# Transformer stack: attention, dense feed-forward, convolution module, mixture of experts

A Trainium2 kernel in raw Bass, and a series of changes to it. Each change is traced through the code, then its result is given.

Each engine runs its own instruction stream, and semaphores alone order the streams. Weight panels arrive by DMA into a ring of seven `raw` slots; the scalar engine rounds each into `w_hi`, the vector engine forms the remainder `w_lo`, both in rings of three, and the tensor engine adds three passes per product in PSUM. `hi_ready`, `lo_ready` and `panel_used` count panels and so guard the slots. Layer norms run on the vector engine, with the GpSimd engine raising variances to the power -0.5 and computing one channel tile of the depthwise convolution. The expert block is a hardware loop that gathers tokens by one-hot matmuls, runs `swiglu`, and scatters the results back.

## The inputs

The reference program's inputs, by name, type and shape:

~~~text
x: float32 [1, 256, 1024]
attn_w_qkv: float32 [1, 1024, 1536]
attn_sink: float32 [1, 16]
attn_w_o: float32 [1, 1024, 1024]
conv_pw1_w: float32 [1, 1024, 2048]
conv_pw1_b: float32 [1, 2048]
conv_dw_w: float32 [1, 31, 1024]
conv_dw_b: float32 [1, 1024]
conv_norm_g: float32 [1, 1024]
conv_norm_b: float32 [1, 1024]
conv_pw2_w: float32 [1, 1024, 1024]
conv_pw2_b: float32 [1, 1024]
ffn_w_gate: float32 [1, 1024, 3584]
ffn_w_up: float32 [1, 1024, 3584]
ffn_w_down: float32 [1, 3584, 1024]
moe_router: float32 [1, 1024, 8]
moe_w_gate: float32 [1, 8, 1024, 3584]
moe_w_up: float32 [1, 8, 1024, 3584]
moe_w_down: float32 [1, 8, 3584, 1024]
ln_mix_g: float32 [2, 1024]
ln_mix_b: float32 [2, 1024]
ln_ffn_g: float32 [2, 1024]
ln_ffn_b: float32 [2, 1024]
~~~

## The kernel

This version passes the check below. Parts that the changes do not touch are left out, as marked.

~~~python
from contextlib import ExitStack
import concourse.bass as bass
from concourse import mybir
import numpy as np
P = 128
D = 1024
T = 256
TT = T // P
KT = D // P
HEADS, KV, HD = 16, 4, 64
PAIRS = HEADS // 2
QT = PAIRS + KV // 2
TAPS, HALF_TAPS = 31, 15
FF = 3584
FB = FF // 512
EXPERTS = 8
BANK = 512
PANEL = 2048
RAW, SPLIT = 7, 3
PER_FFN = 6 * FB
LN_EPS = 1e-5
ALPHA = 4.0 ** 0.25
DVE_EARLY, DVE_LATE, POOL_TILE, PE_TILES = (0, 1, 2), (4,), 3, (5, 6, 7)
TAP_GROUP = 4
N_QKV = 0
N_WO = N_QKV + 6
N_FFN = N_WO + 4
N_PW1 = N_FFN + PER_FFN
N_PW2 = N_PW1 + 8
N_MOE = N_PW2 + 4
C_ID, C_TRI, C_ONE, C_IOTA = 0, 128, 256, 384
C_MASK = C_IOTA + 256
C_COS = C_MASK + 512
C_SIN = C_COS + TT * 32
C_NSIN = C_SIN + TT * 32
C_END = C_NSIN + TT * 32
def build(nc, x, attn_w_qkv, attn_sink, attn_w_o, conv_pw1_w, conv_pw1_b, conv_dw_w, conv_dw_b,
# ... lines 38 to 42 left out
    ALU, ACT, AX = mybir.AluOpType, mybir.ActivationFunctionType, mybir.AxisListType
    ctx = ExitStack()
    def sb(name, shape, dt=fp32, where=ctx):
        return where.enter_context(nc.sbuf_tensor(name, shape, dt))
    def sem(name):
        return ctx.enter_context(nc.semaphore(name))
    with ctx:
# ... lines 50 to 52 left out
        X = sb("X", [P, TT, D])
# ... lines 54 to 63 left out
        psum = ctx.enter_context(nc.psum_tensor("psum", [P, 8, BANK], fp32))
# ... lines 65 to 178 left out
        def number_of(n0, per, e):
            return n0 if e is None else e * per + n0
        def number(n0, e):
            return number_of(n0, PER_FFN, e)
        def landed_at(n0, e):
            if n0 < N_MOE:
                return 16 * dmas_before[n0]
            return number_of(16 * (seen[n0 % RAW] + 1 + (n0 - N_MOE) // RAW), 16 * PER_FFN // RAW, e)
        def wide(w, half, c):
            return w[half * 512:half * 512 + 512, c * 512:c * 512 + 512].rearrange("(k p) n -> p k n", p=P)
        def tall(w, i):
            return w[i * 256:i * 256 + 256, :].rearrange("(k p) n -> p k n", p=P)
        def raw_as(n0, k):
            return raw[:, n0 % RAW, :].rearrange("p (k n) -> p k n", k=k)
        def ffn_panels():
            for j in range(FB):
                for kind in ("gate", "up"):
                    for half in range(2):
                        yield kind, j, half
                if j:
                    for half in range(2):
                        yield "down", j - 1, half
            for half in range(2):
                yield "down", FB - 1, half
        FFN_AT = {what: k for k, what in enumerate(ffn_panels())}
        G_B, U_B, Y_B = (0, 1), (2, 3), ((4, 5), (6, 7))
        XT_BANK = (4, 4, 0, 4)
        def gather_bank(turn, i):
            return 2 * i if isinstance(turn, int) else (0, 0, 2, 2)[i]
        def bank(i, a=0, b=BANK):
            return psum[:, i, a:b]
        def heads_view(ap):
            return ap.rearrange("p (h s d) -> p h s d", s=2, d=HD // 2)
        def rope_table(col, tt, n):
            t = consts[:, col + tt * 32:col + tt * 32 + 32]
            return t.unsqueeze(1).unsqueeze(1).broadcast_to([P, n, 2, 32]) if col == C_COS else \
                t.unsqueeze(1).broadcast_to([P, n, 32])
# ... lines 216 to 218 left out
            def load(n0, e, dst_src):
                if n0 >= RAW:
                    sp.wait_ge(lo_ready, number(n0 - RAW + 1, e))
                for dst, src in dst_src:
                    sp.dma_start(dst, src).then_inc(landed[n0 % RAW], 16)
            def load_ffn(first, e, w_gate, w_up, w_down):
                for k, (kind, j, half) in enumerate(ffn_panels()):
                    if kind == "down":
                        src, dst = tall(w_down, 2 * j + half), raw_as(first + k, 2)
                    else:
                        src, dst = wide(w_gate if kind == "gate" else w_up, half, j), raw_as(first + k, 4)
                    load(first + k, e, [(dst, src)])
# ... lines 231 to 262 left out
        def _(pool):
            pool.dma_start(sink[:, :], attn_sink[0].partition_broadcast(P)).then_inc(sink_in, 16)
            def load_norm(i, g, b):
                if i:
                    pool.wait_ge(x_ready, 4 * i)
                pool.dma_start(ln_gb[:, 0, :], g.partition_broadcast(P)).then_inc(gb_in, 16)
                pool.dma_start(ln_gb[:, 1, :], b.partition_broadcast(P)).then_inc(gb_in, 16)
            load_norm(0, ln_mix_g[0], ln_mix_b[0])
            nc.gpsimd.memset(minus_half[:, :], -0.5).then_inc(half_set, 1)
            for c in range(3):
                for tt in range(TT):
# ... lines 274 to 279 left out
                    else:
                        a = a.rearrange("p (b g d) -> p b g d", b=2, d=HD)
                        b = b.rearrange("p (b g d) -> p b g d", b=2, d=HD)
                        o = roped[:, tt, 4 * c:4 * c + 4, :].rearrange("p g (b d) -> p b g d", b=2)
                    nc.gpsimd.tensor_tensor(o, a, b, ALU.add).then_inc(rope_added, 1)
            def root(i):
                pool.wait_ge(half_set, 1)
                for tt in range(TT):
                    pool.wait_ge(var_ready, 2 * i + tt + 1)
                    nc.gpsimd.tensor_tensor(rstd[:, tt:tt + 1], var_eps[:, tt:tt + 1],
                                            minus_half[:, tt:tt + 1], ALU.pow).then_inc(rstd_ready, 1)
            root(0)
            load_norm(1, ln_ffn_g[0], ln_ffn_b[0])
            nc.gpsimd.memset(glu[:, :, :], 0.0).then_inc(pads_zero, 1)
            nc.gpsimd.memset(tap_rows[:, :], 0.0).then_inc(pads_zero, 1)
            nc.gpsimd.memset(mean_w[:, :], 1.0 / D).then_inc(pads_zero, 1)
            pool.wait_ge(pads_zero, 2)
            pool.dma_start(tap_rows[0:TAPS, :], conv_dw_w[0]).then_inc(conv_in, 16)
# ... lines 298 to 304 left out
            pool.wait_ge(xT_psum, 12)
            nc.gpsimd.tensor_scalar(X[:, :, :], X[:, :, :], ALPHA, None, ALU.mult).then_inc(x_scaled, 1)
            pool.wait_ge(x_scaled, 1)
            pool.wait_ge(conv_in, 96)
            for tt in range(TT):
                nc.gpsimd.tensor_tensor(X[:, tt, :], X[:, tt, :], pw2_b[:, :], ALU.add).then_inc(x_scaled, 1)
            m = POOL_TILE
            pool.wait_ge(taps_ready, 2)
            pool.wait_ge(glu_done, 4)
            nc.gpsimd.tensor_scalar(cv[:, m, :], glu[:, m, 0:T], taps[:, m, 0:1], conv_cols[:, 16 + m:17 + m],
                                    ALU.mult, ALU.add).then_inc(conv_pool, 1)
            with pool.Fori(1, TAPS) as tap:
                pool.wait_ge(conv_pool, tap)
                nc.gpsimd.tensor_tensor(pool_term[:, :], glu[:, m, bass.ds(tap, T)],
                                        taps[:, m, bass.ds(tap, 1)].broadcast_to([P, T]),
                                        ALU.mult).then_inc(pool_term_ready, 1)
                pool.wait_ge(pool_term_ready, tap)
                nc.gpsimd.tensor_tensor(cv[:, m, :], cv[:, m, :], pool_term[:, :], ALU.add).then_inc(conv_pool, 1)
            pool.wait_ge(cvar_ready, 1)
            nc.gpsimd.tensor_tensor(cv_rstd[:, :], cv_var[:, :], minus_half[:, :], ALU.pow).then_inc(crstd_ready, 1)
            root(2)
            load_norm(3, ln_ffn_g[1], ln_ffn_b[1])
            nc.gpsimd.memset(ye_hi[:, :, :].bitcast(fp32), 0.0).then_inc(ye_hi_ready, 1)
            nc.gpsimd.memset(ye_lo[:, :, :].bitcast(fp32), 0.0).then_inc(ye_lo_ready, 1)
            nc.gpsimd.memset(pickT[:, :, :].bitcast(fp32), 0.0).then_inc(pickT_ready, 1)
            nc.gpsimd.memset(slot[:, :, :], -1.0).then_inc(moe_zero, 1)
            nc.gpsimd.memset(combine[:, :, :], 0.0).then_inc(moe_zero, 1)
            pool.wait_ge(logits_psum, 1)
            nc.gpsimd.memset(y_acc[:, :, :], 0.0).then_inc(y_added, 1)
            root(3)
        @block.scalar
        def _(act):
            def round_panel(n0, e=None):
                act.wait_ge(landed[n0 % RAW], landed_at(n0, e))
                if n0 >= SPLIT:
                    act.wait_ge(panel_used, number(n0 - SPLIT + 1, e))
                nc.scalar.activation(w_hi[:, n0 % SPLIT, :], raw[:, n0 % RAW, :], ACT.Copy).then_inc(hi_ready, 1)
            def round_xT(r):
                for b in range(4):
                    act.wait_ge(xT_psum, 4 * r + b + 1)
                    nc.scalar.activation(xT_hi[:, 2 * b:2 * b + 2, :].rearrange("p k t -> p (k t)"),
                                         bank(XT_BANK[r] + b),
                                         ACT.Copy).then_inc(xT_hi_ready, 1)
            round_xT(0)
            for n in range(6):
                round_panel(n)
            for tt in range(TT):
                act.wait_ge(rope_terms, 5 + tt)
                nc.scalar.activation(v[:, tt, :], bank(4 + tt, 256), ACT.Copy).then_inc(v_ready, 1)
            for n in range(N_WO, N_WO + 3):
                round_panel(n)
            for b in (0, 2, 4):
                act.wait_ge(qkT_psum, b + 1)
                nc.scalar.activation(qkT[:, 2 * b:2 * b + 2, :].rearrange("p k t -> p (k t)"), bank(b),
                                     ACT.Copy).then_inc(qkT_act, 1)
            for s in range(PAIRS + 2):
                if s < PAIRS:
# ... lines 362 to 369 left out
                if 1 <= s < PAIRS + 1:
# ... lines 371 to 374 left out
                    nc.scalar.activation(pT[:, j % 2, 0, :, :].rearrange("p k t -> p (k t)"), bank(4),
                                         ACT.Copy).then_inc(pT_act, 1)
                if s >= 2:
                    j = s - 2
                    act.wait_ge(o_psum, j + 1)
                    nc.scalar.activation(xT_hi[:, j, :], bank(6 + j % 2, 0, T), ACT.Copy).then_inc(o_hi, 1)
            round_panel(N_WO + 3)
            round_panel(N_FFN)
            round_xT(1)
            def swiglu(first, e, nt, q0):
                def q(j):
                    return number_of(q0 + j, FB, e)
                def panel(kind, j, half):
                    if e is None and kind == "gate" and j == 0 and half == 0:
                        return
                    round_panel(first + FFN_AT[kind, j, half], e)
                def round_hT(j):
                    act.wait_ge(hT_psum, q(j) + 1)
                    nc.scalar.activation(hT_hi[:, 0:nt].rearrange("p t k n -> p t (k n)"), psum[:, 2:2 + nt, :],
                                         ACT.Copy).then_inc(hT_hi_ready, 1)
                for j in range(FB):
# ... lines 396 to 406 left out
                    if e is not None and j == 1:
                        act.wait_ge(pickT_psum, e + 1)
                        nc.scalar.activation(pickT[:, :, :].rearrange("p s t -> p (s t)"), bank(4),
                                             ACT.Copy).then_inc(pickT_ready, 1)
                    if j:
                        panel("down", j - 1, 0)
# ... lines 413 to 420 left out
                if e is not None:
# ... lines 422 to 424 left out
                    copy_gathered(e + 1, 3)
                    act.wait_ge(panel_used, number(first + PER_FFN, e))
                    nc.scalar.activation(ye_hi[:, 0:nt, :].rearrange("p s (k n) -> p (s k) n", k=2),
                                         psum[:, 4:4 + 2 * nt, :], ACT.Copy).then_inc(ye_hi_ready, 1)
            def copy_gathered(turn, i):
                act.wait_ge(xg_psum, turn * 4 + (i + 1))
                nc.scalar.activation(xg_hi[:, 2 * i:2 * i + 2, :].rearrange("p k t -> p (k t)"),
                                     bank(gather_bank(turn, i)),
                                     ACT.Copy).then_inc(xg_hi_ready, 1)
            swiglu(N_FFN, None, TT, 0)
            round_panel(N_PW1)
            act.wait_ge(conv_colsT, 1)
            nc.scalar.activation(conv_cols[:, :], bank(0, 0, 40), ACT.Copy).then_inc(taps_ready, 1)
            nc.scalar.activation(taps[:, :, :].rearrange("p k t -> p (k t)"), bank(1, 0, KT * 32),
                                 ACT.Copy).then_inc(taps_ready, 1)
            round_panel(N_PW1 + 1)
            round_xT(2)
# ... lines 442 to 453 left out
            for t, m in enumerate(PE_TILES):
                def diagonal(i, tap, group):
                    if t or group is not None:
                        before = (32 * t if group is None else group * TAP_GROUP + 32 * t) + i + 1 - TAP_GROUP
                        act.wait_ge(diag_used, before)
                    nc.scalar.activation(diag[:, i, :], ident, ACT.Copy, scale=tap).then_inc(diag_ready, 1)
                for i in range(TAP_GROUP):
                    diagonal(i, taps[:, m, i:i + 1], None)
                with act.Fori(1, 32 // TAP_GROUP) as group:
                    for i in range(TAP_GROUP):
                        diagonal(i, taps[:, m, bass.ds(group * TAP_GROUP + i, 1)], group)
            for t, m in enumerate(PE_TILES):
                act.wait_ge(diag_used, 32 * (t + 1))
                nc.scalar.activation(cv[:, m, :], bank(t, 0, T), ACT.Identity,
                                     bias=conv_cols[:, 16 + m:17 + m]).then_inc(conv_act, 1)
            for i in range(2):
                act.wait_ge(centred, i + 1)
                nc.scalar.activation(cv_sq[:, 4 * i:4 * i + 4, :], cv[:, 4 * i:4 * i + 4, :],
                                     ACT.Square).then_inc(squared, 1)
            for n in range(N_PW2, N_PW2 + 3):
                round_panel(n)
            for i in range(2):
                act.wait_ge(scaled, i + 1)
                for m in range(4 * i, 4 * i + 4):
                    nc.scalar.activation(cv_sq[:, m, :], cv[:, m, :], ACT.Silu, scale=conv_cols[:, 24 + m:25 + m],
                                         bias=conv_cols[:, 32 + m:33 + m]).then_inc(act_out, 1)
                act.wait_ge(act_out, 4 * i + 4)
                nc.scalar.activation(xT_hi[:, 4 * i:4 * i + 4, :], cv_sq[:, 4 * i:4 * i + 4, :], ACT.Copy).then_inc(z_hi, 1)
            round_panel(N_PW2 + 3)
            round_panel(N_MOE)
            round_panel(N_MOE + 1)
            for b in (0, 2):
                act.wait_ge(xT_psum, 12 + b + 1)
                nc.scalar.activation(router_x[:, 2 * b:2 * b + 2, :].rearrange("p k t -> p (k t)"), bank(4 + b),
                                     ACT.Copy).then_inc(rx_act, 1)
            act.wait_ge(x_ready, 12)
            nc.scalar.activation(xT_hi[:, :, :].rearrange("p k t -> p (k t)"), X[:, :, :].rearrange("p t d -> p (t d)"),
                                 ACT.Copy).then_inc(x_hi_ready, 1)
            act.wait_ge(gate_arg_ready, 1)
            nc.scalar.activation(gate_exp[:, :], gate_arg[:, :], ACT.Exp).then_inc(gate_exp_ready, 1)
            act.wait_ge(moe_zero, 2)
            for i in range(4):
                copy_gathered(0, i)
            act.wait_ge(routed, 1)
            with act.Fori(0, EXPERTS) as e:
                both_tiles = act.value_load(two_tiles[0:1, bass.ds(e, 1)], min_val=0, max_val=1)
                with act.If(both_tiles > 0):
                    swiglu(N_MOE, e, TT, FB)
                with act.Else():
                    swiglu(N_MOE, e, 1, FB)
        @block.vector
        def _(dve):
            steps = [0]
            def step(ins):
                steps[0] += 1
                ins.then_inc(dve_done, 1)
                dve.wait_ge(dve_done, steps[0])
            def rest_panel(n0, e=None):
                dve.wait_ge(hi_ready, number(n0 + 1, e))
                if n0 >= SPLIT:
                    dve.wait_ge(panel_used, number(n0 - SPLIT + 1, e))
                nc.vector.tensor_tensor(w_lo[:, n0 % SPLIT, :], raw[:, n0 % RAW, :],
                                        w_hi[:, n0 % SPLIT, :].bitcast(fp32), ALU.subtract).then_inc(lo_ready, 1)
            def rest_xT(r):
                for b in range(4):
                    dve.wait_ge(xT_hi_ready, 4 * r + b + 1)
                    d = slice(2 * b, 2 * b + 2)
                    nc.vector.tensor_tensor(xT_lo[:, d, :].rearrange("p k t -> p (k t)"), bank(XT_BANK[r] + b),
                                            xT_hi[:, d, :].rearrange("p k t -> p (k t)").bitcast(fp32),
                                            ALU.subtract).then_inc(xT_lo_ready, 1)
# ... lines 524 to 527 left out
            for c in range(3):
                dve.wait_ge(panel_used, 2 * c + 2)
                for tt in range(TT):
                    i = 2 * c + tt
                    n = 4 if c == 2 else 8
                    src = heads_view(bank(2 * c + tt, 0, n * HD))
                    if i >= 2:
                        dve.wait_ge(rope_added, i - 1)
                    nc.vector.tensor_tensor(heads_view(rope_cos[:, i % 2, 0:n * HD]), src,
                                            rope_table(C_COS, tt, n), ALU.mult)
                    dst = heads_view(rope_sin[:, i % 2, 0:n * HD])
                    nc.vector.tensor_tensor(dst[:, :, 0, :], src[:, :, 1, :], rope_table(C_NSIN, tt, n), ALU.mult)
                    nc.vector.tensor_tensor(dst[:, :, 1, :], src[:, :, 0, :], rope_table(C_SIN, tt, n),
                                            ALU.mult).then_inc(rope_terms, 1)
            rest_panel(N_WO)
            for b in (1, 3):
                dve.wait_ge(qkT_psum, b + 1)
                nc.vector.tensor_copy(qkT[:, 2 * b:2 * b + 2, :].rearrange("p k t -> p (k t)"),
                                      bank(b)).then_inc(qkT_dve, 1)
            dve.wait_ge(sink_in, 16)
            step(nc.vector.tensor_scalar(neg_sink[:, :], sink[:, :], -1.0, None, ALU.mult))
            mask = consts[:, C_MASK:C_MASK + 512].unsqueeze(1).broadcast_to([P, 2, 512])
            for s in range(PAIRS + 3):
                if s < PAIRS:
                    k = s % 3
                    dve.wait_ge(scores, s + 1)
                    if s >= 3:
                        dve.wait_ge(pT_psum, s - 2)
                    for b in range(2):
                        nc.vector.scalar_tensor_tensor(
                            probs[:, k, 2 * b:2 * b + 2, :].rearrange("p q t -> p (q t)"), bank(2 * (s % 2) + b),
                            HD ** -0.5, mask[:, 0, :], ALU.mult, ALU.add).then_inc(masked, 1)
                    for b in range(2):
                        dve.wait_ge(masked, 2 * s + b + 1)
# ... lines 562 to 566 left out
                    step(nc.vector.scalar_tensor_tensor(by_head(neg_max), by_head(row_max), -1.0, sinks(neg_sink),
                                                        ALU.mult, ALU.min))
                    nc.vector.tensor_tensor(by_head(sink_arg), by_head(neg_max), sinks(sink), ALU.add).then_inc(maxed, 1)
                if s == 0:
                    rest_panel(N_WO + 1)
# ... lines 572 to 596 left out
            def layer_norm(i, mix, alpha, wait_tile):
                halves = [slice(512 * k, 512 * k + 512) for k in range(2)]
                dve.wait_ge(gb_in, 32 * (i + 1))
                for tt in range(TT):
                    wait_tile(tt)
                    for k, s in enumerate(halves):
                        nc.vector.scalar_tensor_tensor(X[:, tt, s], X[:, tt, s], alpha, mix(tt, k),
                                                       ALU.mult, ALU.add).then_inc(dve_done, 1)
                        steps[0] += 1
                    for k, s in enumerate(halves):
# ... lines 607 to 611 left out
                    nc.vector.tensor_scalar(var_eps[:, tt:tt + 1], mean_var[:, tt, 1:2], LN_EPS, None,
                                            ALU.add).then_inc(var_ready, 1)
                    for k, s in enumerate(halves):
                        nc.vector.scalar_tensor_tensor(X[:, tt, s], X[:, tt, s], mean_var[:, tt, 0:1],
                                                       ln_gb[:, 0, s], ALU.subtract, ALU.mult).then_inc(dve_done, 1)
                        steps[0] += 1
                    dve.wait_ge(rstd_ready, 2 * i + tt + 1)
                    for k, s in enumerate(halves):
                        dve.wait_ge(dve_done, steps[0] - 1 + k)
                        nc.vector.scalar_tensor_tensor(X[:, tt, s], X[:, tt, s], rstd[:, tt:tt + 1],
                                                       ln_gb[:, 1, s], ALU.mult, ALU.add).then_inc(x_ready, 1)
            def summed(i, panels):
                return lambda tt: dve.wait_ge(panel_used, panels) if tt else dve.wait_ge(tile_summed, i + 1)
            layer_norm(0, lambda tt, k: bank(2 * tt + k), ALPHA, summed(0, N_WO + 4))
            rest_xT(1)
            def swiglu(first, e, nt, q0):
                def q(j):
                    return number_of(q0 + j, FB, e)
                def panel(kind, j, half):
                    if e is None and kind == "gate" and j == 0 and half == 0:
                        return
                    rest_panel(first + FFN_AT[kind, j, half], e)
                def rest_hT(j):
                    dve.wait_ge(hT_hi_ready, q(j) + 1)
                    flat = lambda t: t[:, 0:nt].rearrange("p t k n -> p t (k n)")
                    nc.vector.tensor_tensor(flat(hT_lo), psum[:, 2:2 + nt, :], flat(hT_hi).bitcast(fp32),
                                            ALU.subtract).then_inc(hT_lo_ready, 1)
                for j in range(FB):
                    if j or e is None:
# ... lines 641 to 653 left out
                    if j:
                        panel("down", j - 1, 0)
                        panel("down", j - 1, 1)
                    dve.wait_ge(panel_used, number(first + FFN_AT["up", j, 1] + 1, e))
                    dve.wait_ge(silu_done, q(j) + 1)
                    if e is not None or j:
                        dve.wait_ge(hT_psum, q(j))
                    nc.vector.tensor_tensor(h[:, 0:nt, :], h_silu[:, 0:nt, :], psum[:, 2:2 + nt, :],
                                            ALU.mult).then_inc(h_ready, 1)
                if e is not None:
                    copy_gathered(e + 1, 0)
                panel("down", FB - 1, 0)
                rest_hT(FB - 1)
                if e is not None:
                    copy_gathered(e + 1, 1)
                panel("down", FB - 1, 1)
                if e is not None:
                    rest_panel(first + PER_FFN, e)
                    copy_gathered(e + 1, 2)
                    rest_panel(first + PER_FFN + 1, e)
                    copy_gathered(e + 1, 3)
                    dve.wait_ge(ye_hi_ready, e + 2)
                    rows = lambda t: t[:, 0:nt, :].rearrange("p s (k n) -> p (s k) n", k=2)
                    nc.vector.tensor_tensor(rows(ye_lo), psum[:, 4:4 + 2 * nt, :], rows(ye_hi).bitcast(fp32),
                                            ALU.subtract).then_inc(ye_lo_ready, 1)
            def copy_gathered(turn, i):
                dve.wait_ge(xg_psum, turn * 4 + (i + 1))
                nc.vector.tensor_copy(xg_lo[:, 2 * i:2 * i + 2, :].rearrange("p k t -> p (k t)"),
                                      bank(gather_bank(turn, i) + 1)).then_inc(xg_lo_ready, 1)
            def one_hot(e):
                for tt in range(TT):
                    last = nc.vector.tensor_scalar(pick[:, tt, :], consts[:, C_IOTA:C_IOTA + T], slot[:, tt, e], None,
                                                   ALU.is_equal)
                last.then_inc(pick_ready, 1)
            def add_scattered(e, tt):
                dve.wait_ge(scattered, e * 2 + (tt + 1))
                for k in range(2):
                    s = slice(512 * k, 512 * k + 512)
                    gate = combine[:, tt, e:e + 1] if e is EXPERTS else combine[:, tt, bass.ds(e, 1)]
                    dve.wait_ge(y_added, e * 4 + 1)
                    nc.vector.scalar_tensor_tensor(y_acc[:, tt, s], bank(4 + 2 * tt + k), gate, y_acc[:, tt, s],
                                                   ALU.mult, ALU.add).then_inc(y_added, 1)
            swiglu(N_FFN, None, TT, 0)
            rest_panel(N_PW1)
# ... lines 698 to 702 left out
            def gated(c):
                dve.wait_ge(panel_used, N_PW1 + 4 * c + 4)
                for m in range(4):
                    col = 4 * c + m
                    dve.wait_ge(sig_done, col + 1)
                    nc.vector.scalar_tensor_tensor(glu[:, col, HALF_TAPS:HALF_TAPS + T], bank(m, 0, T),
                                                   conv_cols[:, col:col + 1], sig[:, m, :], ALU.add,
                                                   ALU.mult).then_inc(glu_done, 1)
            def convolve(tiles, done, first_tap, taps_end):
                if first_tap == 0:
                    for m in tiles:
                        nc.vector.tensor_scalar(cv[:, m, :], glu[:, m, 0:T], taps[:, m, 0:1],
                                                conv_cols[:, 16 + m:17 + m], ALU.mult, ALU.add).then_inc(conv_dve, 1)
                with dve.Fori(max(first_tap, 1), taps_end) as tap:
                    for i, m in enumerate(tiles):
                        dve.wait_ge(conv_dve, tap * len(tiles) + (done + i + 1 - len(tiles)))
                        nc.vector.scalar_tensor_tensor(cv[:, m, :], glu[:, m, bass.ds(tap, T)],
                                                       taps[:, m, bass.ds(tap, 1)], cv[:, m, :], ALU.mult,
                                                       ALU.add).then_inc(conv_dve, 1)
            for n in range(N_PW1 + 2, N_PW1 + 5):
                rest_panel(n)
# ... lines 724 to 729 left out
            convolve(DVE_EARLY, 0, 4, 10)
            gated(1)
            convolve(DVE_EARLY, 0, 10, TAPS)
            dve.wait_ge(glu_done, 8)
            convolve(DVE_LATE, TAPS * len(DVE_EARLY), 0, TAPS)
            by_token = lambda b: bank(b, 0, T).unsqueeze(1).broadcast_to([P, KT // 2, T])
            halves = [slice(4 * i, 4 * i + 4) for i in range(2)]
            dve.wait_ge(mean_psum, 1)
            for m in halves:
                nc.vector.tensor_tensor(cv[:, m, :], cv[:, m, :], by_token(4), ALU.subtract).then_inc(centred, 1)
            rest_panel(N_PW2)
            dve.wait_ge(cvar_psum, 1)
            nc.vector.tensor_scalar(cv_var[:, :], psum[:, 5:8:2, 0], LN_EPS, None, ALU.add).then_inc(cvar_ready, 1)
            dve.wait_ge(crstd_ready, 1)
            for tt in range(TT):
                nc.vector.tensor_scalar(diag[:, tt, :], ident, cv_rstd[:, tt:tt + 1], None,
                                        ALU.mult).then_inc(crstd_diag, 1)
            dve.wait_ge(crstd_psum, 1)
            for m in halves:
                nc.vector.tensor_tensor(cv[:, m, :], cv[:, m, :], by_token(6), ALU.mult).then_inc(scaled, 1)
            rest_panel(N_PW2 + 1)
            for i, m in enumerate(halves):
                dve.wait_ge(z_hi, i + 1)
                nc.vector.tensor_tensor(xT_lo[:, m, :], cv_sq[:, m, :], xT_hi[:, m, :].bitcast(fp32),
                                        ALU.subtract).then_inc(z_lo, 1)
# ... lines 755 to 777 left out
            for tt in range(TT):
                step(nc.vector.tensor_scalar(chosen2[:, tt, :], iota8, top_idx_f[:, tt, 1:2], None, ALU.is_equal))
                step(nc.vector.scalar_tensor_tensor(chosen[:, tt, :], iota8, top_idx_f[:, tt, 0:1], chosen2[:, tt, :],
                                                    ALU.is_equal, ALU.add))
            dve.wait_ge(moe_zero, 2)
            nc.vector.memset(combine[:, :, 0:1], 0.0).then_inc(chosen_ready, 1)
            dve.wait_ge(gate_exp_ready, 1)
# ... lines 785 to 816 left out
        def _(pe):
            def three_passes(o, st, mv, start, stop):
                nc.tensor.matmul(o, st[0], mv[0], start=start, stop=False)
                nc.tensor.matmul(o, st[0], mv[1], start=False, stop=False)
                return nc.tensor.matmul(o, st[1], mv[0], start=False, stop=stop)
            def both(hi, lo, *at):
                return hi[at], lo[at]
            def panel(n0, a, b):
                return w_hi[:, n0 % SPLIT, a:b], w_lo[:, n0 % SPLIT, a:b]
            def wide_panel(n0, e, half, banks, lhs):
                pe.wait_ge(lo_ready, number(n0 + 1, e))
                for tt, b in enumerate(banks):
                    for kk in range(4):
                        last = three_passes(bank(b), lhs(4 * half + kk, tt), panel(n0, 512 * kk, 512 * kk + 512),
                                            half == 0 and kk == 0, half == 1 and kk == 3)
                return last.then_inc(panel_used, 1)
            def tall_tile(n0, tt, pair, lhs, start, stop):
                for kk in range(2):
                    for k, b in enumerate(pair):
                        at = D * kk + 512 * k
                        last = three_passes(bank(b), lhs(kk, tt), panel(n0, at, at + 512),
                                            start and kk == 0, stop and kk == 1)
                return last
            def tall_panel(n0, e, banks, lhs, start, stop=False):
                pe.wait_ge(lo_ready, number(n0 + 1, e))
                for tt, pair in enumerate(banks):
                    last = tall_tile(n0, tt, pair, lhs, start, stop)
                return last.then_inc(panel_used, 1)
            def last_tall_panels(n0, banks, lhs0, lhs1):
                for tt, pair in enumerate(banks):
                    if tt == 0:
                        pe.wait_ge(lo_ready, n0 + 1)
                    first = tall_tile(n0, tt, pair, lhs0, False, False)
                    if tt == 0:
                        pe.wait_ge(lo_ready, n0 + 2)
                        tall_tile(n0 + 1, tt, pair, lhs1, False, True).then_inc(tile_summed, 1)
                first.then_inc(panel_used, 1)
                tall_tile(n0 + 1, tt, pair, lhs1, False, True).then_inc(panel_used, 1)
            def x_cols(kt, tt):
                at = (slice(None), kt, slice(tt * P, tt * P + P))
                return xT_hi[at], xT_lo[at]
            def transpose_x(r):
                def put(kt, tt):
                    at = (kt % 2) * T + tt * P
                    return nc.tensor.transpose(bank(XT_BANK[r] + kt // 2, at, at + P), X[:, tt, kt * P:kt * P + P],
                                               ident)
# ... lines 863 to 876 left out
            def wait_xT(r, half):
                pe.wait_ge(xT_lo_ready, 4 * r + 2 + 2 * half)
# ... lines 879 to 938 left out
            def swiglu(first, e, nt, q0, lhs):
                gb, ub, yb = G_B[:nt], U_B[:nt], Y_B[:nt]
                def q(j):
                    return number_of(q0 + j, FB, e)
                def hidden(half):
                    return lambda kk, tt: (hT_hi[:, tt, 2 * half + kk, :], hT_lo[:, tt, 2 * half + kk, :])
                def down(j, half):
                    if half == 0:
                        pe.wait_ge(hT_lo_ready, q(j) + 1)
                    tall_panel(first + FFN_AT["down", j, half], e, yb, hidden(half), j == 0 and half == 0,
                               j == FB - 1 and half == 1)
                for j in range(FB):
                    last_block = e is not None and j == FB - 1
                    if e is not None or j:
                        pe.wait_ge(silu_done, q(j))
                    for half in range(2):
                        if e is None and j == 0:
                            wait_xT(1, half)
                        elif e is not None and j == 0:
                            pe.wait_ge(xg_hi_ready, e * 4 + (2 + 2 * half))
                            pe.wait_ge(xg_lo_ready, e * 4 + (2 + 2 * half))
                        wide_panel(first + FFN_AT["gate", j, half], e, half, gb, lhs)
                    if e is not None and j == 1:
                        pe.wait_ge(y_added, e * 4 + 3)
                        for st in range(TT):
                            for tt in range(TT):
                                last = nc.tensor.transpose(bank(4, st * T + tt * P, st * T + tt * P + P),
                                                           pick[:, tt, st * P:st * P + P].bitcast(fp32), ident)
                        last.then_inc(pickT_psum, 1)
                    if e is not None or j:
                        pe.wait_ge(hT_lo_ready, q(j))
                    for half in range(2):
                        wide_panel(first + FFN_AT["up", j, half], e, half, ub, lhs)
                    if e is not None and j == 1:
                        pe.wait_ge(pickT_ready, e + 2)
                        pe.wait_ge(y_added, e * 4 + 5)
                    if j:
                        down(j - 1, 0)
                        if last_block:
                            pe.wait_ge(silu_done, q(j) + 1)
                            gather(e + 1, 0)
                        down(j - 1, 1)
                    if e is not None and j == 0:
                        pe.wait_ge(ye_lo_ready, e + 1)
                        pe.wait_ge(pickT_ready, e + 1)
                        scatter()
                    pe.wait_ge(h_ready, q(j) + 1)
                    for tt in range(nt):
                        for kk in range(4):
                            last = nc.tensor.transpose(bank(ub[tt], kk * P, kk * P + P), h[:, tt, kk * P:kk * P + P],
                                                       ident)
                    last.then_inc(hT_psum, 1)
                if e is None:
                    pe.wait_ge(hT_lo_ready, FB)
                    last_tall_panels(first + PER_FFN - 2, yb, hidden(0), hidden(1))
                    return
                gather(e + 1, 1)
                down(FB - 1, 0)
                gather(e + 1, 2)
                down(FB - 1, 1)
                gather(e + 1, 3)
            def gather(turn, i):
                if isinstance(turn, int):
                    pe.wait_ge(pick_ready, 1)
                elif i:
                    pe.wait_ge(xg_hi_ready, turn * 4 + i)
                    pe.wait_ge(xg_lo_ready, turn * 4 + i)
                else:
                    pe.wait_ge(pick_ready, turn + 1)
                for b, part in enumerate((xT_hi, xT_lo)):
                    rows = part[:, :, :].rearrange("p k t -> p (k t)")
                    for kk in range(2):
                        for tt in range(TT):
                            at = tt * D + (2 * i + kk) * P
                            last = nc.tensor.matmul(bank(gather_bank(turn, i) + b, kk * T, kk * T + T),
                                                    rows[:, at:at + P], pick[:, tt, :],
                                                    start=tt == 0, stop=tt == 1)
                last.then_inc(xg_psum, 1)
            def scatter():
                for tt in range(TT):
                    for k in range(2):
                        for st in range(TT):
                            for part in (ye_hi, ye_lo):
                                last = nc.tensor.matmul(bank(4 + 2 * tt + k), pickT[:, st, tt * P:tt * P + P],
                                                        part[:, st, 512 * k:512 * k + 512],
                                                        start=st == 0 and part is ye_hi, stop=st == 1 and part is ye_lo)
                    last.then_inc(scattered, 1)
# ... lines 1026 to 1055 left out
            for t, m in enumerate(PE_TILES):
                for i in range(TAP_GROUP):
                    pe.wait_ge(diag_ready, 32 * t + i + 1)
                    nc.tensor.matmul(bank(t, 0, T), diag[:, i, :], glu[:, m, i:i + T], start=i == 0,
                                     stop=False, skip_group_check=True).then_inc(diag_used, 1)
                with pe.Fori(1, 32 // TAP_GROUP) as group:
                    for i in range(TAP_GROUP):
# ... lines 1063 to 1069 left out
                if m in PE_TILES:
                    pe.wait_ge(conv_act, PE_TILES.index(m) + 1)
                elif m == POOL_TILE:
                    pe.wait_ge(conv_pool, TAPS)
                else:
                    pe.wait_ge(conv_dve, TAPS * (len(DVE_EARLY) if m in DVE_EARLY else len(DVE_EARLY + DVE_LATE)))
                last = nc.tensor.matmul(bank(4, 0, T), mean_w[:, :], cv[:, m, :], start=k == 0, stop=k == KT - 1)
            last.then_inc(mean_psum, 1)
            for i in range(2):
                pe.wait_ge(squared, i + 1)
                for tt in range(TT):
                    for m in range(4 * i, 4 * i + 4):
                        last = nc.tensor.matmul(bank(5 + 2 * tt, 0, 1), cv_sq[:, m, tt * P:tt * P + P],
                                                mean_w[:, 0:1], start=m == 0, stop=m == KT - 1)
            last.then_inc(cvar_psum, 1)
            pe.wait_ge(crstd_diag, 2)
            for tt in range(TT):
                last = nc.tensor.matmul(bank(6, tt * P, tt * P + P), ones, diag[:, tt, :], start=True, stop=True)
            last.then_inc(crstd_psum, 1)
            pe.wait_ge(z_lo, 1)
            for i in range(2):
                tall_panel(N_PW2 + i, None, ((0, 1), (2, 3)), x_tiles[i], i == 0)
            pe.wait_ge(z_lo, 2)
            last_tall_panels(N_PW2 + 2, ((0, 1), (2, 3)), x_tiles[2], x_tiles[3])
            pe.wait_ge(scaled, 2)
            transpose_x(3)
# ... lines 1096 to 1107 left out
            nc.tensor.matmul(bank(4, 0, EXPERTS), ones, chosen[:, 0, :], start=True, stop=False)
            nc.tensor.matmul(bank(4, 0, EXPERTS), ones, chosen[:, 1, :], start=False, stop=True).then_inc(slot_psum, 1)
            pe.wait_ge(routed, 1)
            def g_cols(kt, tt):
                at = (slice(None), kt, slice(tt * P, tt * P + P))
                return xg_hi[at], xg_lo[at]
# ... lines 1114 to 1126 left out
_INS = ['x', 'attn_w_qkv', 'attn_sink', 'attn_w_o', 'conv_pw1_w', 'conv_pw1_b', 'conv_dw_w', 'conv_dw_b',
# ... lines 1128 to 1147 left out
def kernel(**inputs):
# ... lines 1149 to 1152 left out
    for name in _INS:
        a = np.ascontiguousarray(inputs[name])
        arrays[f"in_{name}_dram"] = a
        args.append(nc.dram_tensor(f"in_{name}_dram", a.shape, mybir.dt.from_np(a.dtype), kind="ExternalInput").ap())
    c = shape_constants()
    arrays["shape_consts_dram"] = c
    args.append(nc.dram_tensor("shape_consts_dram", c.shape, mybir.dt.float32, kind="ExternalInput").ap())
    args.append(nc.dram_tensor("out_0_dram", (1, T, D), mybir.dt.float32, kind="ExternalOutput").ap())
# ... lines 1161 to 1164 left out
~~~

## The check

Each version is built for the chip and then run in the instruction-level simulator with its race detector on. The run must end, and the outputs must be finite and agree with the reference within bounds. A version can fail by a data race (a PSUM bank conflict among them), a semaphore race, a deadlock, NaN or inf, wrong values, a read of memory that it has not written, or a refusal by the build. The simulator fills memory that was never written with NaN and refuses most reads of bytes that still belong to an earlier tile.

## Change 1, to the kernel above

~~~diff
--- before.py
+++ after.py
@@ -954,12 +954,9 @@
                     for half in range(2):
                         if e is None and j == 0:
                             wait_xT(1, half)
-                        elif e is not None and j == 0:
-                            pe.wait_ge(xg_hi_ready, e * 4 + (2 + 2 * half))
-                            pe.wait_ge(xg_lo_ready, e * 4 + (2 + 2 * half))
                         wide_panel(first + FFN_AT["gate", j, half], e, half, gb, lhs)
                     if e is not None and j == 1:
-                        pe.wait_ge(y_added, e * 4 + 3)
+                        pe.wait_ge(y_added, e * 4 + 5)
                         for st in range(TT):
                             for tt in range(TT):
                                 last = nc.tensor.transpose(bank(4, st * T + tt * P, st * T + tt * P + P),
@@ -971,7 +968,6 @@
                         wide_panel(first + FFN_AT["up", j, half], e, half, ub, lhs)
                     if e is not None and j == 1:
                         pe.wait_ge(pickT_ready, e + 2)
-                        pe.wait_ge(y_added, e * 4 + 5)
                     if j:
                         down(j - 1, 0)
                         if last_block:
@@ -988,15 +984,14 @@
                             last = nc.tensor.transpose(bank(ub[tt], kk * P, kk * P + P), h[:, tt, kk * P:kk * P + P],
                                                        ident)
                     last.then_inc(hT_psum, 1)
-                if e is None:
-                    pe.wait_ge(hT_lo_ready, FB)
-                    last_tall_panels(first + PER_FFN - 2, yb, hidden(0), hidden(1))
-                    return
-                gather(e + 1, 1)
+                if e is not None:
+                    gather(e + 1, 1)
                 down(FB - 1, 0)
-                gather(e + 1, 2)
+                if e is not None:
+                    gather(e + 1, 2)
                 down(FB - 1, 1)
-                gather(e + 1, 3)
+                if e is not None:
+                    gather(e + 1, 3)
             def gather(turn, i):
                 if isinstance(turn, int):
                     pe.wait_ge(pick_ready, 1)
~~~

The change drops the tensor engine's waits on `xg_hi_ready` and `xg_lo_ready` before the expert gate panels, moves its `y_added` wait earlier, and replaces `last_tall_panels` with `down` in the dense `swiglu`. Two things are to be checked: whether every `xg_hi` and `xg_lo` column is written before `wide_panel` reads it, and whether `tile_summed` reaches each count that `layer_norm` waits for.

`copy_gathered` fills two of the eight kt columns per call and adds 1, so turn `e` is complete at `e * 4 + 4`. For `half` 1, `wide_panel` reads kt 4 to 7. The nearest wait left is in `gather(e + 1, 3)` of the expert before, `turn * 4 + i`, which is three copies. `lo_ready` does not cover the fourth: the vector engine runs `rest_panel(first + PER_FFN + 1, e)` ahead of `copy_gathered(e + 1, 3)`. Columns 6 and 7 are therefore read unordered, but the dense block runs before any expert.

`tile_summed` rises inside `last_tall_panels`, once per call. `summed` makes tile 0 of norm `i` wait for `i + 1`; norm 1, fed by `load_norm(1, ln_ffn_g[0], ln_ffn_b[0])`, closes the dense block and needs 2. That block now ends in `down(FB - 1, 1)`, whose `tall_panel` adds only to `panel_used`, so the count stays at 1.

The next call, `last_tall_panels(N_PW2 + 2, ...)`, stands behind `pe.wait_ge(z_lo, 2)`. The vector engine raises `z_lo` in the convolution module, after norm 1. Each engine waits for the other, before the expert loop.

Verdict: it deadlocks.

Result: the version deadlocked.

~~~text
DeadlockException: Deadlock detected!
simulate(): machine quiescent with 51 timeline(s) still parked — deadlock:
  core 0 I-174: parked on SemWait { wait: SyncWait { sync_type: semaphore, id: 108, ant_name: Some("lo_ready"), wait_mode: sem_ge_imm, wait_value: Some(54), wait_reg: None }, receive_overhead_ns: 0 }
  core 0 I-2280: parked on SemWait { wait: SyncWait { sync_type: semaphore, id: 122, ant_name: Some("tile_summed"), wait_mode: sem_ge_imm, wait_value: Some(2), wait_reg: None }, receive_overhead_ns: 7 }
  core 0 I-2281: parked on DeviceAcquire { device: Engine { engine: DVE, component: WAIT_STAGE }, role: OTHER, parts: DeviceParts { mask: 65535, mode: 0 } }
  core 0 I-2283: parked on DeviceAcquire { device: Engine { engine: DVE, component: WAIT_STAGE }, role: OTHER, parts: DeviceParts { mask: 65535, mode: 0 } }
[cut]
~~~

## Change 2, to the kernel above

~~~diff
--- before.py
+++ after.py
@@ -315,9 +315,8 @@
                                     ALU.mult, ALU.add).then_inc(conv_pool, 1)
             with pool.Fori(1, TAPS) as tap:
                 pool.wait_ge(conv_pool, tap)
-                nc.gpsimd.tensor_tensor(pool_term[:, :], glu[:, m, bass.ds(tap, T)],
-                                        taps[:, m, bass.ds(tap, 1)].broadcast_to([P, T]),
-                                        ALU.mult).then_inc(pool_term_ready, 1)
+                nc.gpsimd.tensor_scalar(pool_term[:, :], glu[:, m, bass.ds(tap, T)], taps[:, m, bass.ds(tap, 1)],
+                                        None, ALU.mult).then_inc(pool_term_ready, 1)
                 pool.wait_ge(pool_term_ready, tap)
                 nc.gpsimd.tensor_tensor(cv[:, m, :], cv[:, m, :], pool_term[:, :], ALU.add).then_inc(conv_pool, 1)
             pool.wait_ge(cvar_ready, 1)
~~~

The change computes `pool_term` with a `tensor_scalar` that takes the `taps` column as a per-partition scalar, in place of a `tensor_tensor` with that column broadcast. Two things are to be checked: whether the scalar operand at `bass.ds(tap, 1)` supplies each partition's own tap on every iteration, and whether `conv_pool` and `pool_term_ready` order every write of `pool_term` against the additions that read it.

The scalar engine writes `taps` once, and `pool.wait_ge(taps_ready, 2)` stands before the loop. Each channel tile has 32 tap columns, and `tap` runs from 1 to 30. `taps[:, m, bass.ds(tap, 1)]` is a [128, 1] column in which each partition holds the tap of its own channel. `tensor_scalar` on this engine already takes `taps[:, m, 0:1]` that way for tap 0, and `convolve` passes the register-indexed column as a scalar. The former operand repeated that same value over `T` columns, so every product is the same.

The first `tensor_scalar` raises `conv_pool` to 1, and each addition adds 1. Iteration `tap` waits for `conv_pool` at `tap`, which the first `tensor_scalar` supplies for `tap` 1 and the addition of iteration `tap - 1` after that; the earlier reader of `pool_term` has finished before it is overwritten. The multiply keeps its increment of `pool_term_ready`, and the addition waits for `tap`. These are completion waits, which the Trainium skill's GPSIMD Engine Reference asks for where a Pool instruction reads partitions that a different core wrote in the one before. After 30 iterations `conv_pool` is 31, the `TAPS` that the mean matmuls wait for.

Verdict: it passes the check.

Result: the version passed the check.

## Change 3, on top of change 2

~~~diff
--- before.py
+++ after.py
@@ -738,7 +738,7 @@
                 nc.vector.tensor_tensor(cv[:, m, :], cv[:, m, :], by_token(4), ALU.subtract).then_inc(centred, 1)
             rest_panel(N_PW2)
             dve.wait_ge(cvar_psum, 1)
-            nc.vector.tensor_scalar(cv_var[:, :], psum[:, 5:8:2, 0], LN_EPS, None, ALU.add).then_inc(cvar_ready, 1)
+            nc.vector.tensor_scalar(cv_var[:, :], bank(5, 0, TT), LN_EPS, None, ALU.add).then_inc(cvar_ready, 1)
             dve.wait_ge(crstd_ready, 1)
             for tt in range(TT):
                 nc.vector.tensor_scalar(diag[:, tt, :], ident, cv_rstd[:, tt:tt + 1], None,
@@ -1078,8 +1078,8 @@
                 pe.wait_ge(squared, i + 1)
                 for tt in range(TT):
                     for m in range(4 * i, 4 * i + 4):
-                        last = nc.tensor.matmul(bank(5 + 2 * tt, 0, 1), cv_sq[:, m, tt * P:tt * P + P],
-                                                mean_w[:, 0:1], start=m == 0, stop=m == KT - 1)
+                        last = nc.tensor.matmul(bank(5, tt, tt + 1), cv_sq[:, m, tt * P:tt * P + P], mean_w[:, 0:1],
+                                                start=m == 0, stop=m == KT - 1, skip_group_check=True)
             last.then_inc(cvar_psum, 1)
             pe.wait_ge(crstd_diag, 2)
             for tt in range(TT):
~~~

The change puts both token tiles' variance sums into columns 0 and 1 of bank 5, with `skip_group_check=True`, and reads `cv_var` from those columns. Two things are to be checked: whether the `tensor_scalar` writing `cv_var` reads the column of each tile in order, and whether column 0's partial sum keeps accumulating across the `start` matmul of column 1.

Tile `tt` now writes `bank(5, tt, tt + 1)`, and `bank(5, 0, TT)` is columns 0 and 1 of that bank. `cv_var` thus receives tile 0 and then tile 1, the order in which `cv_rstd[:, tt:tt + 1]` is used. `cvar_psum` is raised by the last matmul, and matmuls complete in program order. The read takes the right elements.

The loops run `i`, then `tt`, then `m`. For `i` = 0, column 0 accumulates m = 0 to 3, and then column 1 begins with `start=m == 0`. Its output covers 128 partitions, which is all four quadrants. The Trainium skill's PSUM page states that such a first matmul clears the written bits of the whole 2 KiB bank on those quadrants, not only of its own column.

Column 0 keeps its data but loses its bits. For `i` = 1, m = 4 arrives there with `start` false, finds the bit clear and overwrites; m = 5 to 7 then add. Column 0 ends with four of eight channel tiles, while column 1 has all eight. The first token tile's variance lacks half its channels, its `cv_rstd` is too large, and its normalised values are wrong.

Verdict: it gives wrong values.

Result: the version gave wrong values.

~~~text
output 0 (1, 256, 1024): relative error 9.457e-02 (under 2e-2 is asked for); farthest at (0, 21, 999): 1.4399302005767822 for 0.6649158000946045
~~~

## Change 4, on top of change 2

~~~diff
--- before.py
+++ after.py
@@ -1078,8 +1078,8 @@
                 pe.wait_ge(squared, i + 1)
                 for tt in range(TT):
                     for m in range(4 * i, 4 * i + 4):
-                        last = nc.tensor.matmul(bank(5 + 2 * tt, 0, 1), cv_sq[:, m, tt * P:tt * P + P],
-                                                mean_w[:, 0:1], start=m == 0, stop=m == KT - 1)
+                        last = nc.tensor.matmul(bank(5, tt, tt + 1), cv_sq[:, m, tt * P:tt * P + P], mean_w[:, 0:1],
+                                                start=m == 0, stop=m == KT - 1, skip_group_check=True)
             last.then_inc(cvar_psum, 1)
             pe.wait_ge(crstd_diag, 2)
             for tt in range(TT):
~~~

The change directs the variance matmuls of both token tiles to columns 0 and 1 of bank 5, with `skip_group_check=True`, and leaves the read that forms `cv_var` as it was. Two things are to be checked: whether column 0's partial sum keeps accumulating across the `start` matmul of column 1, and whether `psum[:, 5:8:2, 0]` names the elements that hold the two sums.

The loops run `i`, then `tt`, then `m`, and each output covers all 128 partitions. Column 0 of bank 5 takes m = 0 to 3, and then column 1 starts with `start=m == 0`. The Trainium skill's PSUM page states that this clears the written bits of the whole bank on the quadrants written. At m = 4 column 0 is overwritten and keeps only four channel tiles. That sum is wrong, yet it is a sum of squares from `cv_sq` times 1/1024, so it is finite and not negative.

`psum[:, 5:8:2, 0]` steps over banks by two: bank 5 column 0 and bank 7 column 0. The second tile's sum lies in bank 5 column 1, which this read does not name, and no variance matmul writes bank 7 any longer.

Bank 7 holds an earlier product. Among its printed earlier users are `bank(6 + j % 2, 0, T)` in attention and the pair `(6, 7)` of `Y_B`, both signed sums. `cv_var` adds only 1e-5. Where the stale number is below -1e-5, `ALU.pow` with -0.5 has no real result, and `cv_rstd` becomes NaN before any output is compared.

Verdict: it produces NaN or inf.

Result: the version produced NaN or inf.

~~~text
NonfiniteError: cv_rstd has 60 nan elements, 46.875%
~~~
